# Two-layer hybrid trunk: FFNs, attention, depthwise convolution, gated embeddings

A Trainium2 kernel in Tile, and a series of changes to it. Each change is traced through the code, then its result is given.

The kernel keeps 256 tokens of the residual stream in two persistent tiles `h` and runs two layers, each with a first FFN, a mixer (sliding-window attention with sinks beside a 31-tap depthwise convolution), a second FFN and an embedding gate. Each `Unit` loads a block of weights by DMA into `raw` and splits it into `hi` and `lo` F32R tiles, and TensorE sums the three products of `triple` into PSUM. ScalarE does activations and copies, VectorE evacuates PSUM and runs the convolution taps, and GpSimd does the rotary products, masks and small statistics. Persistent tiles live in `cp`, weight rings in `wp`, working tiles in `wk` by tag, matmul outputs and the convolution sums in `ps`, transposes and the sums of `feature_r` in `pt`. Tile tracks every read and write of a tile, places the semaphores, and hands a tag's slots out in first-write order.

## The inputs

The reference program's inputs, by name, type and shape:

~~~text
x: float32 [1, 256, 1024]
p: float32 [2, 1, 256, 256]
positions: int32 [1, 256]
ffn1_norm: float32 [2, 1024]
ffn1_w_gate_up: float32 [2, 1024, 5632]
ffn1_w_down: float32 [2, 2816, 1024]
mix_norm: float32 [2, 1024]
w_in: float32 [2, 1024, 1792]
sinks: float32 [2, 8]
conv_w: float32 [2, 31, 512]
conv_b: float32 [2, 512]
conv_ln_g: float32 [2, 512]
conv_ln_b: float32 [2, 512]
attn_out_norm: float32 [2, 512]
conv_out_norm: float32 [2, 512]
w_out: float32 [2, 1024, 1024]
ffn2_norm: float32 [2, 1024]
ffn2_w_gate_up: float32 [2, 1024, 5632]
ffn2_w_down: float32 [2, 2816, 1024]
w_ple: float32 [2, 256, 1024]
ple_norm: float32 [2, 1024]
w_ple_gate: float32 [2, 1024, 1024]
final_norm: float32 [1024]
~~~

## The kernel

This version passes the check below.

~~~python
import math
from contextlib import ExitStack
import numpy as np
import concourse.bass as bass
import concourse.tile as tile
from concourse import mybir
from concourse._compat import with_exitstack
from concourse.masks import make_identity
F32 = mybir.dt.float32
F32R = mybir.dt.float32r
BF16 = mybir.dt.bfloat16
I32 = mybir.dt.int32
AF = mybir.ActivationFunctionType
ALU = mybir.AluOpType
PSUM = bass.MemoryType.PSUM
P = 128
D = 1024
KD = D // P
FF = 2816
FC = 256
NFC = FF // FC
DEPTH = 2
HD = 64
NH = 8
NKV = 2
G = 4
CH = 512
CW = 31
PLE = 256
EPS = 1e-6
NEG = -1e30
RING = 5
@with_exitstack
def hybrid_trunk_kernel(
    ctx: ExitStack,
    tc: tile.TileContext,
    x: bass.AP,
    p: bass.AP,
    positions: bass.AP,
    ffn1_norm: bass.AP,
    ffn1_w_gate_up: bass.AP,
    ffn1_w_down: bass.AP,
    mix_norm: bass.AP,
    w_in: bass.AP,
    sinks: bass.AP,
    conv_w: bass.AP,
    conv_b: bass.AP,
    conv_ln_g: bass.AP,
    conv_ln_b: bass.AP,
    attn_out_norm: bass.AP,
    conv_out_norm: bass.AP,
    w_out: bass.AP,
    ffn2_norm: bass.AP,
    ffn2_w_gate_up: bass.AP,
    ffn2_w_down: bass.AP,
    w_ple: bass.AP,
    ple_norm: bass.AP,
    w_ple_gate: bass.AP,
    final_norm: bass.AP,
    out: bass.AP,
):
    nc = tc.nc
    V, S, GP, T = nc.vector, nc.scalar, nc.gpsimd, nc.tensor
    cp = ctx.enter_context(tc.tile_pool(name="cp", bufs=1))
    wp = ctx.enter_context(tc.tile_pool(name="wp", bufs=RING))
    wk = ctx.enter_context(tc.tile_pool(name="wk", bufs=2))
    ps = ctx.enter_context(tc.tile_pool(name="ps", bufs=6, space=PSUM))
    pt = ctx.enter_context(tc.tile_pool(name="pt", bufs=2, space=PSUM))
    def bank():
        return ps.tile([P, 512], F32, tag="mm", name="bank")
    def tbank():
        return pt.tile([P, 512], F32, tag="tp", name="tbank")
    def wf(name="wf"):
        return wk.tile([P, 512], F32, tag="wf", name=name, bufs=8)
    def wr(name="wr"):
        return wk.tile([P, 512], F32R, tag="wr", name=name, bufs=10)
    def small(n, name="st", dt=F32):
        return wk.tile([P, n], dt, tag=f"st{n}", name=name, bufs=6)
    def split_lo(eng, lo, src, hi):
        eng.tensor_tensor(out=lo, in0=src, in1=hi.bitcast(F32), op=ALU.subtract)
    class Unit:
        def __init__(self, kc, n, parts, eng):
            self.kc, self.n, self.parts, self.eng = kc, n, parts, eng
            self.hi = self.lo = None
        def load(self):
            if self.hi is not None:
                return
            kc, n = self.kc, self.n
            raw = wp.tile([P, kc, n], F32, tag="raw", name="raw", bufs=3)
            hi = wp.tile([P, kc, n], F32R, tag="hi", name="hi")
            lo = wp.tile([P, kc, n], F32R, tag="lo", name="lo")
            for dst, src in self.parts:
                nc.sync.dma_start(dst(raw), src)
            step = max(1, kc // 2)
            for k0 in range(0, kc, step):
                sl = slice(k0, k0 + step)
                S.copy(hi[:, sl, :], raw[:, sl, :])
                split_lo(self.eng, lo[:, sl, :], raw[:, sl, :], hi[:, sl, :])
            self.hi, self.lo = hi, lo
    def rows(ap, k0, kn):
        return ap[k0 * P:(k0 + kn) * P, :].rearrange("(k p) n -> p k n", p=P)
    def unit_plain(w, k0, kn, c0, cn, eng=None):
        return Unit(kn, cn, [(lambda r: r, rows(w, k0, kn)[:, :, c0:c0 + cn])], eng or V)
    def unit_gu(w, j, k0, kn):
        c = j * FC
        return Unit(kn, 2 * FC, [
            (lambda r: r[:, :, 0:FC], rows(w, k0, kn)[:, :, c:c + FC]),
            (lambda r: r[:, :, FC:2 * FC], rows(w, k0, kn)[:, :, FF + c:FF + c + FC]),
        ], V)
    def unit_attn_rows(w, c0, cn, eng):
        def part(kv):
            src = w[kv * G * HD:(kv + 1) * G * HD, c0:c0 + cn].rearrange("(g d) n -> d g n", d=HD)
            return (lambda r: r[kv * HD:(kv + 1) * HD], src)
        return Unit(G, cn, [part(0), part(1)], eng)
    def triple(xh, xl, wh, wl):
        return [(xh, wh), (xh, wl), (xl, wh)]
    def mms(dst, terms, first=True, last=True):
        n = len(terms)
        for i, (a, b) in enumerate(terms):
            T.matmul(dst, a, b, start=first and i == 0, stop=last and i == n - 1)
    h = [cp.tile([P, D], F32, name=f"h{t}") for t in range(2)]
    def h_load(t):
        for c in range(2):
            nc.sync.dma_start(h[t][:, c * 512:(c + 1) * 512], x[0, t * P:(t + 1) * P, c * 512:(c + 1) * 512])
    h_load(0)
    ident = cp.tile([P, P], F32, name="ident")
    make_identity(nc, ident)
    ones = cp.tile([P, 1], F32, name="ones")
    GP.memset(ones, 1.0)
    mhalf = cp.tile([P, 1], F32, name="mhalf")
    GP.memset(mhalf, -0.5)
    halfpi = cp.tile([P, 1], F32, name="halfpi")
    GP.memset(halfpi, math.pi / 2)
    prow0 = cp.tile([16, P], F32, name="prow0")
    nc.sync.dma_start(prow0, ffn1_norm.rearrange("l (a b) -> (l a) b", b=P))
    h_load(1)
    NPR = 2 * (8 + 8 + 4 * 5)
    off = {}
    pcol = cp.tile([P, 16 + NPR], F32, name="pcol")
    def gain(l, name):
        o, n = off[name]
        return pcol[:, o + l * n:o + (l + 1) * n]
    off["ffn1"] = (0, 8)
    tb = tbank()
    T.transpose(tb[:, 0:16], prow0, ident[0:16, 0:16])
    V.tensor_copy(pcol[:, 0:16], tb[:, 0:16])
    def load_gains():
        prow = wf("prow")[0:NPR, 0:P]
        o = 0
        for name, ap in (("mix", mix_norm), ("ffn2", ffn2_norm), ("conv", conv_out_norm), ("cb", conv_b),
                         ("lg", conv_ln_g), ("lb", conv_ln_b)):
            n = ap.shape[1] // P
            GP.dma_start(prow[o:o + 2 * n, :], ap.rearrange("l (a b) -> (l a) b", b=P))
            off[name] = (16 + o, n)
            o += 2 * n
        off["attn"] = (16 + o, 4)
        for l in range(DEPTH):
            for kv in range(NKV):
                GP.dma_start(prow[o + 4 * l:o + 4 * l + 4, kv * HD:(kv + 1) * HD],
                             attn_out_norm[l, kv * G * HD:(kv + 1) * G * HD].rearrange("(g d) -> g d", d=HD))
        tb = tbank()
        T.transpose(tb[:, 0:NPR], prow, ident[0:NPR, 0:NPR])
        V.tensor_copy(pcol[:, 16:16 + NPR], tb[:, 0:NPR])
    def scratch():
        return wk.tile([P, D], BF16, tag="wf", name="scratch", bufs=8)
    def rms_r(ms, name="r"):
        e = small(1, "ms_eps")
        GP.tensor_scalar(out=e, in0=ms, scalar1=EPS, scalar2=None, op0=ALU.add)
        r = small(1, name)
        GP.tensor_tensor(out=r, in0=e, in1=mhalf, op=ALU.pow)
        return r
    def stats(t):
        ms = small(1, "ms")
        S.activation(scratch(), h[t], AF.Square, scale=1.0 / math.sqrt(D), accum_out=ms)
        return rms_r(ms)
    def bc(g, n=P):
        return g.unsqueeze(2).to_broadcast([P, g.shape[1], n])
    def transposed(t, g):
        xh = wk.tile([P, KD, P], F32R, tag=f"xh{t}", name=f"xh{t}", bufs=1)
        xl = wk.tile([P, KD, P], F32R, tag=f"xl{t}", name=f"xl{t}", bufs=1)
        for b in range(2):
            tb = tbank()
            for i in range(4):
                c = 4 * b + i
                T.transpose(tb[:, i * P:(i + 1) * P], h[t][:, c * P:(c + 1) * P], ident)
            src = tb.rearrange("q (k m) -> q k m", k=4)
            sl = slice(4 * b, 4 * b + 4)
            if g is not None:
                xg = wf("xg").rearrange("q (k m) -> q k m", k=4)
                V.tensor_tensor(out=xg, in0=src, in1=bc(g[:, sl]), op=ALU.mult)
                src = xg
            S.copy(xh[:, sl, :], src)
            split_lo(V, xl[:, sl, :], src, xh[:, sl, :])
        return xh, xl
    def run_ffn(l, wgu, wdn, gname, first=False):
        g = gain(l, gname)
        X, r = [None, None], [None, None]
        for t in range(2):
            X[t] = transposed(t, g)
            r[t] = stats(t)
        acc = [[bank() for _ in range(2)] for _ in range(2)]
        H1, HT, DN = {}, {}, {}
        def gu(j, t, us):
            b = bank()
            terms = []
            for k in range(KD):
                u = us[k // 4]
                terms += triple(X[t][0][:, k, :], X[t][1][:, k, :], u.hi[:, k % 4, :], u.lo[:, k % 4, :])
            mms(b, terms)
            s = wk.tile([P, FC], F32, tag="sg", name="sg", bufs=3)
            S.activation(s, b[:, 0:FC], AF.Silu, scale=r[t])
            o = wk.tile([P, FC], F32, tag="h1", name="h1", bufs=4)
            V.scalar_tensor_tensor(out=o, in0=b[:, FC:2 * FC], scalar=r[t], in1=s, op0=ALU.mult, op1=ALU.mult)
            H1[j, t] = o
        def tr(j):
            tb = tbank()
            for k in range(2):
                for t in range(2):
                    T.transpose(tb[:, k * 256 + t * P:k * 256 + (t + 1) * P], H1[j, t][:, k * P:(k + 1) * P], ident)
            hi, lo = wr("hT_hi"), wr("hT_lo")
            S.copy(hi, tb)
            split_lo(V, lo, tb, hi)
            HT[j] = (hi, lo)
        def dn(j, t):
            u = DN[j]
            hi, lo = HT[j]
            for n in range(2):
                terms = []
                for k in range(2):
                    sl = slice(k * 256 + t * P, k * 256 + (t + 1) * P)
                    ns = slice(n * 512, (n + 1) * 512)
                    terms += triple(hi[:, sl], lo[:, sl], u.hi[:, k, ns], u.lo[:, k, ns])
                mms(acc[t][n], terms, j == 0, j == NFC - 1)
        def epi(t):
            for n in range(2):
                ns = slice(n * 512, (n + 1) * 512)
                V.scalar_tensor_tensor(out=h[t][:, ns], in0=acc[t][n], scalar=0.5, in1=h[t][:, ns],
                                       op0=ALU.mult, op1=ALU.add)
        for j in range(NFC):
            us = [unit_gu(wgu, j, 0, 4), unit_gu(wgu, j, 4, 4)]
            for u in us:
                u.load()
            DN[j] = unit_plain(wdn, 2 * j, 2, 0, D)
            gu(j, 0, us)
            if j > 0:
                tr(j - 1)
            gu(j, 1, us)
            if first and j == 2:
                load_gains()
                rope_tables()
                mixer_consts()
            if j > 0 and j < NFC - 1:
                DN[j - 1].load()
                dn(j - 1, 0)
                if j < NFC - 2:
                    dn(j - 1, 1)
        a, b, c = NFC - 3, NFC - 2, NFC - 1
        DN[b].load()
        dn(b, 0)
        tr(c)
        dn(a, 1)
        DN[c].load()
        dn(c, 0)
        epi(0)
        dn(b, 1)
        dn(c, 1)
        epi(1)
    cos2 = [cp.tile([P, 16], F32, name=f"cos{t}") for t in range(2)]
    sin2 = [cp.tile([P, 16], F32, name=f"sin{t}") for t in range(2)]
    def rope_tables():
        ex = (-np.arange(0, 16, 2, dtype=np.float32) / np.float32(16)).astype(np.float32)
        inv = np.power(np.float32(500000.0), ex, dtype=np.float32)
        invt = cp.tile([P, 8], F32, name="invt")
        for i in range(8):
            GP.memset(invt[:, i:i + 1], float(inv[i]))
        c1 = 6.28125
        c2 = float(np.float32(round((2 * math.pi - c1) * 2 ** 20) / 2 ** 20))
        c3 = float(np.float32(2 * math.pi - c1 - c2))
        magic = 1.5 * 2 ** 23
        for t in range(2):
            pi_ = small(1, "pi", I32)
            GP.dma_start(pi_, positions[0, t * P:(t + 1) * P].rearrange("(a b) -> a b", b=1))
            pf = small(1, "pf")
            V.tensor_copy(pf, pi_)
            ang = small(8, "ang")
            V.tensor_scalar(out=ang, in0=invt, scalar1=pf, scalar2=None, op0=ALU.mult)
            n = small(8, "n")
            V.tensor_scalar(out=n, in0=ang, scalar1=1.0 / (2 * math.pi), scalar2=magic, op0=ALU.mult, op1=ALU.add)
            V.tensor_scalar(out=n, in0=n, scalar1=magic, scalar2=None, op0=ALU.subtract)
            for c in (c1, c2, c3):
                V.scalar_tensor_tensor(out=ang, in0=n, scalar=-c, in1=ang, op0=ALU.mult, op1=ALU.add)
            V.tensor_scalar(out=ang, in0=ang, scalar1=3.1415925, scalar2=-3.1415925, op0=ALU.min, op1=ALU.max)
            ab = small(8, "ab")
            V.tensor_scalar(out=n, in0=ang, scalar1=-1.0, scalar2=None, op0=ALU.mult)
            V.tensor_tensor(out=ab, in0=ang, in1=n, op=ALU.max)
            S.activation(sin2[t][:, 8:16], ang, AF.Sin)
            S.activation(cos2[t][:, 0:8], ab, AF.Sin, scale=-1.0, bias=halfpi)
            V.tensor_scalar(out=sin2[t][:, 0:8], in0=sin2[t][:, 8:16], scalar1=-1.0, scalar2=None, op0=ALU.mult)
            V.tensor_copy(cos2[t][:, 8:16], cos2[t][:, 0:8])
    masks = [cp.tile([P, 128 * (b + 1)], F32, name=f"mask{b}") for b in range(2)]
    kTz = [cp.tile([P, NKV, 256], F32R, name=f"kT{i}") for i in range(2)]
    vz = [[cp.tile([P, NKV, P], F32R, name=f"v{t}{i}") for i in range(2)] for t in range(2)]
    wconv = [cp.tile([P, 4, CW], F32, name=f"wconv{l}") for l in range(DEPTH)]
    sinkb = [cp.tile([P, NH], F32, name=f"sink{l}") for l in range(DEPTH)]
    def mixer_consts():
        GP.memset(masks[0], 0.0)
        GP.affine_select(masks[0], masks[0], pattern=[[-1, 128]], compare_op=ALU.is_ge, fill=NEG,
                         base=0, channel_multiplier=1)
        GP.memset(masks[1], 0.0)
        GP.affine_select(masks[1], masks[1], pattern=[[1, 256]], compare_op=ALU.is_gt, fill=NEG,
                         base=0, channel_multiplier=-1)
        GP.affine_select(masks[1], masks[1], pattern=[[-1, 256]], compare_op=ALU.is_ge, fill=NEG,
                         base=128, channel_multiplier=1)
        for i in range(2):
            GP.memset(kTz[i].bitcast(F32), 0.0)
            for t in range(2):
                GP.memset(vz[t][i].bitcast(F32), 0.0)
        for l in range(DEPTH):
            GP.dma_start(sinkb[l], sinks[l].partition_broadcast(P))
            cw = wf("cw")
            GP.dma_start(cw[0:CW, :], conv_w[l])
            tb = tbank()
            for c in range(4):
                T.transpose(tb[:, c * CW:(c + 1) * CW], cw[0:CW, c * P:(c + 1) * P], ident[0:CW, 0:CW])
            V.tensor_copy(wconv[l].rearrange("q c k -> q (c k)"), tb[:, 0:4 * CW])
    def feature_r(sq, n):
        tb = tbank()
        for c in range(4):
            T.matmul(tb[:, 0:1], sq[:, c * P:(c + 1) * P], ones, start=c == 0, stop=c == 3)
        ms = small(1, "ms")
        V.tensor_scalar(out=ms, in0=tb[:, 0:1], scalar1=1.0 / n, scalar2=None, op0=ALU.mult)
        return rms_r(ms)
    def mixer(l):
        g = gain(l, "mix")
        w = w_in[l]
        X, r, r8 = [None] * 2, [None] * 2, [None] * 2
        for t in range(2):
            X[t] = transposed(t, g)
            r[t] = stats(t)
            r8[t] = small(1, "r8")
            GP.tensor_scalar(out=r8[t], in0=r[t], scalar1=HD ** -0.5, scalar2=None, op0=ALU.mult)
        def proj(us, t, n, per):
            b = bank()
            terms = []
            for k in range(KD):
                u = us[k // per]
                terms += triple(X[t][0][:, k, :], X[t][1][:, k, :], u.hi[:, k % per, :], u.lo[:, k % per, :])
            mms(b[:, 0:n], terms)
            return b
        uca = [unit_plain(w, k, 4, 768, 512) for k in (0, 4)]
        ucg = [unit_plain(w, k, 4, 1280, 512) for k in (0, 4)]
        for u in uca + ucg:
            u.load()
        uT = [wk.tile([P, 4, P + t * (CW - 1)], F32, tag=f"uT{t}", name=f"uT{t}", bufs=1) for t in range(2)]
        for t in range(2):
            ca = proj(uca, t, 512, 4)
            cg = proj(ucg, t, 512, 4)
            sg = wf("sig")
            S.activation(sg, cg, AF.Sigmoid, scale=r[t])
            uu = wf("u")
            V.scalar_tensor_tensor(out=uu, in0=ca, scalar=r[t], in1=sg, op0=ALU.mult, op1=ALU.mult)
            tb = tbank()
            for c in range(4):
                T.transpose(tb[:, c * P:(c + 1) * P], uu[:, c * P:(c + 1) * P], ident)
            tv = tb.rearrange("q (c m) -> q c m", c=4)
            S.copy(uT[t][:, :, t * (CW - 1):], tv)
            if t == 0:
                S.copy(uT[1][:, :, 0:CW - 1], tv[:, :, P - CW + 1:P])
        ukv = unit_plain(w, 0, 8, 512, 256, GP)
        uq = [unit_plain(w, k, 4, 0, 512, GP) for k in (0, 4)]
        qT = [None, None]
        ukv.load()
        for u in uq:
            u.load()
        for t in range(2):
            bkv = proj([ukv], t, 256, 8)
            k_ = wk.tile([P, NKV, HD], F32, tag="k", name="k", bufs=2)
            S.activation(k_, bkv[:, 0:128].rearrange("q (a b) -> q a b", a=NKV), AF.Copy, scale=r[t])
            for kv in range(NKV):
                cs = slice(kv * HD, (kv + 1) * HD)
                src = bkv[:, 128 + kv * HD:128 + (kv + 1) * HD]
                S.activation(vz[t][0][:, kv, cs], src, AF.Copy, scale=r[t])
                V.scalar_tensor_tensor(out=vz[t][1][:, kv, cs], in0=src, scalar=r[t],
                                       in1=vz[t][0][:, kv, cs].bitcast(F32), op0=ALU.mult, op1=ALU.subtract)
            rope(k_, NKV, t)
            tb = tbank()
            T.transpose(tb[:, 0:P], k_.rearrange("q a b -> q (a b)"), ident)
            for kv in range(NKV):
                rs = slice(kv * HD, (kv + 1) * HD)
                hi = kTz[0][rs, kv, t * P:(t + 1) * P]
                S.copy(hi, tb[rs, 0:P])
                split_lo(V, kTz[1][rs, kv, t * P:(t + 1) * P], tb[rs, 0:P], hi)
        for t in range(2):
            bq = proj(uq, t, 512, 4)
            q_ = wf("q")
            S.activation(q_.rearrange("q (g a d) -> q a g d", g=G, a=NKV),
                         bq.rearrange("q (a g d) -> q a g d", g=G, a=NKV), AF.Copy, scale=r8[t])
            rope(q_.rearrange("q (n d) -> q n d", d=HD), NH, t)
            tb = tbank()
            for c in range(4):
                T.transpose(tb[:, c * P:(c + 1) * P], q_[:, c * P:(c + 1) * P], ident)
            hi, lo = wr("q_hi"), wr("q_lo")
            S.copy(hi, tb)
            split_lo(V, lo, tb, hi)
            qT[t] = (hi, lo)
        uwa = [unit_attn_rows(w_out[l], n * 512, 512, GP) for n in range(2)]
        for u in uwa:
            u.load()
        AT, rA = [None] * 2, [None] * 2
        for b in range(2):
            nk = P * (b + 1)
            m = small(NH, "m")
            pr = []
            for gg in range(G):
                sb = bank()
                cs = slice(gg * P, (gg + 1) * P)
                kh, kl = (kTz[0], kTz[1])
                if b == 0:
                    kh, kl = kh[:, :, 0:P], kl[:, :, 0:P]
                mms(sb[:, 0:NKV * nk], triple(qT[b][0][:, cs], qT[b][1][:, cs], kh, kl))
                sm = wf("sm")
                for kv in range(NKV):
                    hh = kv * G + gg
                    ks = slice(kv * nk, (kv + 1) * nk)
                    V.tensor_tensor_reduce(out=sm[:, ks], in0=sb[:, ks], in1=masks[b], scale=1.0,
                                           scalar=sinkb[l][:, hh:hh + 1], op0=ALU.add, op1=ALU.max,
                                           accum_out=m[:, hh:hh + 1])
                pr.append(sm)
            nm = small(NH, "nm")
            V.tensor_scalar(out=nm, in0=m, scalar1=-1.0, scalar2=None, op0=ALU.mult)
            es = small(NH, "es")
            V.tensor_tensor(out=es, in0=sinkb[l], in1=m, op=ALU.subtract)
            S.activation(es, es, AF.Exp)
            den = small(NH, "den")
            for gg in range(G):
                for kv in range(NKV):
                    hh = kv * G + gg
                    ks = slice(kv * nk, (kv + 1) * nk)
                    S.activation(pr[gg][:, ks], pr[gg][:, ks], AF.Exp, bias=nm[:, hh:hh + 1],
                                 accum_out=den[:, hh:hh + 1])
            V.tensor_tensor(out=den, in0=den, in1=es, op=ALU.add)
            V.reciprocal(den, den)
            for gg in range(G):
                for kv in range(NKV):
                    hh = kv * G + gg
                    ks = slice(kv * nk, (kv + 1) * nk)
                    S.activation(pr[gg][:, ks], pr[gg][:, ks], AF.Copy, scale=den[:, hh:hh + 1])
            terms = []
            for kc in range(b + 1):
                for kv in range(NKV):
                    tb = tbank()
                    for gg in range(G):
                        T.transpose(tb[:, gg * P:(gg + 1) * P],
                                    pr[gg][:, kv * nk + kc * P:kv * nk + (kc + 1) * P], ident)
                    hi, lo = wr("p_hi"), wr("p_lo")
                    S.copy(hi, tb)
                    split_lo(V, lo, tb, hi)
                    terms += triple(vz[kc][0][:, kv, :], vz[kc][1][:, kv, :], hi, lo)
            ob = bank()
            mms(ob, terms)
            sq = wf("sq")
            S.activation(sq, ob, AF.Square)
            a = wf("a")
            V.tensor_tensor(out=a.rearrange("q (k m) -> q k m", k=4), in0=ob.rearrange("q (k m) -> q k m", k=4),
                            in1=bc(gain(l, "attn")), op=ALU.mult)
            hi, lo = wr("a_hi"), wr("a_lo")
            S.copy(hi, a)
            split_lo(GP, lo, a, hi)
            AT[b] = (hi, lo)
            rA[b] = feature_r(sq, CH)
        def out_rows(us, F, t, rr):
            for n in range(2):
                b = bank()
                terms = []
                for k in range(4):
                    cs = slice(k * P, (k + 1) * P)
                    terms += triple(F[0][:, cs], F[1][:, cs], us[n].hi[:, k, :], us[n].lo[:, k, :])
                mms(b, terms)
                ns = slice(n * 512, (n + 1) * 512)
                V.scalar_tensor_tensor(out=h[t][:, ns], in0=b, scalar=rr, in1=h[t][:, ns],
                                       op0=ALU.mult, op1=ALU.add)
        for t in range(2):
            out_rows(uwa, AT[t], t, rA[t])
        up = unit_plain(w_ple[l], 0, 2, 0, D, GP)
        up.load()
        uwc = [unit_plain(w_out[l], 4, 4, n * 512, 512, GP) for n in range(2)]
        for u in uwc:
            u.load()
        cb = gain(l, "cb")
        def conv(t):
            acc = bank()
            y = wk.tile([P, 512], F32, tag="y", name="y", bufs=1)
            for s in range(CW):
                for c in range(4):
                    ws = wconv[l][:, c, CW - 1 - s:CW - s]
                    if t == 0:
                        cs, src = slice(c * P + s, (c + 1) * P), uT[0][:, c, 0:P - s]
                    else:
                        cs, src = slice(c * P, (c + 1) * P), uT[1][:, c, CW - 1 - s:CW - 1 - s + P]
                    if s == 0:
                        V.tensor_scalar(out=acc[:, cs], in0=src, scalar1=ws, scalar2=cb[:, c:c + 1],
                                        op0=ALU.mult, op1=ALU.add)
                    else:
                        dst = acc if s < CW - 1 else y
                        V.scalar_tensor_tensor(out=dst[:, cs], in0=src, scalar=ws, in1=acc[:, cs],
                                               op0=ALU.mult, op1=ALU.add)
            if t == 0:
                v = slice(0, CW - 1)
                V.tensor_copy(y.rearrange("q (c m) -> q c m", c=4)[:, :, v],
                              acc.rearrange("q (c m) -> q c m", c=4)[:, :, v])
            return y
        e = ple(l, up)
        CT, rB = [None] * 2, [None] * 2
        for t in range(2):
            y = conv(t)
            tb = tbank()
            for c in range(4):
                T.transpose(tb[:, c * P:(c + 1) * P], y[:, c * P:(c + 1) * P], ident)
            bs = small(6, "bs")
            V.bn_stats(bs, tb)
            mv = small(2, "mv")
            V.bn_aggr(mv, bs)
            rs = rms_r(mv[:, 1:2])
            yn = wf("yn")
            V.tensor_scalar(out=yn, in0=tb, scalar1=mv[:, 0:1], scalar2=rs, op0=ALU.subtract, op1=ALU.mult)
            tb = tbank()
            for c in range(4):
                T.transpose(tb[:, c * P:(c + 1) * P], yn[:, c * P:(c + 1) * P], ident)
            co = wf("co")
            for c in range(4):
                cs = slice(c * P, (c + 1) * P)
                S.activation(co[:, cs], tb[:, cs], AF.Silu, scale=gain(l, "lg")[:, c:c + 1],
                             bias=gain(l, "lb")[:, c:c + 1])
            sq = wf("sq")
            S.activation(sq, co, AF.Square)
            a = wf("a")
            V.tensor_tensor(out=a.rearrange("q (k m) -> q k m", k=4), in0=co.rearrange("q (k m) -> q k m", k=4),
                            in1=bc(gain(l, "conv")), op=ALU.mult)
            hi, lo = wr("c_hi"), wr("c_lo")
            S.copy(hi, a)
            split_lo(V, lo, a, hi)
            CT[t] = (hi, lo)
            rB[t] = feature_r(sq, CH)
        for t in range(2):
            out_rows(uwc, CT[t], t, rB[t])
        return e
    def rope(q, n, t):
        c3 = cos2[t].unsqueeze(1).to_broadcast([P, n, 16])
        s3 = sin2[t].unsqueeze(1)
        t1 = wk.tile([P, NH, 16], F32, tag="rp1", name="rp1", bufs=2)[:, 0:n, :]
        t2 = wk.tile([P, NH, 16], F32, tag="rp2", name="rp2", bufs=2)[:, 0:n, :]
        GP.tensor_tensor(out=t1, in0=q[:, :, 0:16], in1=c3, op=ALU.mult)
        GP.tensor_tensor(out=t2[:, :, 0:8], in0=q[:, :, 8:16], in1=s3[:, :, 0:8].to_broadcast([P, n, 8]), op=ALU.mult)
        GP.tensor_tensor(out=t2[:, :, 8:16], in0=q[:, :, 0:8], in1=s3[:, :, 8:16].to_broadcast([P, n, 8]), op=ALU.mult)
        GP.tensor_tensor(out=q[:, :, 0:16], in0=t1, in1=t2, op=ALU.add)
    def bcast_row(ap):
        b = wk.tile([P, D], F32, tag="brow", name="brow", bufs=1)
        GP.dma_start(b, ap.partition_broadcast(P))
        return b
    def ple(l, up):
        pn = bcast_row(ple_norm[l])
        e = [cp.tile([P, D], F32, tag=f"e{t}", name=f"e{t}") for t in range(2)]
        for t in range(2):
            pin = wk.tile([P, PLE], F32, tag="pin", name="pin", bufs=2)
            GP.dma_start(pin, p[l, 0, t * P:(t + 1) * P, :])
            tb = tbank()
            for k in range(2):
                T.transpose(tb[:, k * P:(k + 1) * P], pin[:, k * P:(k + 1) * P], ident)
            hi, lo = wr("pe_hi"), wr("pe_lo")
            S.copy(hi[:, 0:256], tb[:, 0:256])
            split_lo(V, lo[:, 0:256], tb[:, 0:256], hi[:, 0:256])
            ms2 = small(2, "ms2")
            bb = []
            for n in range(2):
                b = bank()
                ns = slice(n * 512, (n + 1) * 512)
                terms = []
                for k in range(2):
                    cs = slice(k * P, (k + 1) * P)
                    terms += triple(hi[:, cs], lo[:, cs], up.hi[:, k, ns], up.lo[:, k, ns])
                mms(b, terms)
                S.activation(scratch()[:, ns], b, AF.Square, scale=1.0 / math.sqrt(D), accum_out=ms2[:, n:n + 1])
                bb.append(b)
            ms = small(1, "ms")
            GP.tensor_tensor(out=ms, in0=ms2[:, 0:1], in1=ms2[:, 1:2], op=ALU.add)
            rr = rms_r(ms)
            for n in range(2):
                ns = slice(n * 512, (n + 1) * 512)
                V.scalar_tensor_tensor(out=e[t][:, ns], in0=bb[n], scalar=rr, in1=pn[:, ns],
                                       op0=ALU.mult, op1=ALU.mult)
        return e
    def gate(l, e):
        w = w_ple_gate[l]
        X = [transposed(t, None) for t in range(2)]
        us = {}
        for n in range(2):
            for kk in range(2):
                us[n, kk] = unit_plain(w, 4 * kk, 4, n * 512, 512)
                us[n, kk].load()
            for t in range(2):
                b = bank()
                terms = []
                for k in range(KD):
                    u = us[n, k // 4]
                    terms += triple(X[t][0][:, k, :], X[t][1][:, k, :], u.hi[:, k % 4, :], u.lo[:, k % 4, :])
                mms(b, terms)
                ns = slice(n * 512, (n + 1) * 512)
                sg = wf("gsig")
                S.activation(sg, b, AF.Sigmoid)
                V.tensor_tensor(out=sg, in0=sg, in1=e[t][:, ns], op=ALU.mult)
                V.tensor_tensor(out=h[t][:, ns], in0=sg, in1=h[t][:, ns], op=ALU.add)
    for l in range(DEPTH):
        run_ffn(l, ffn1_w_gate_up[l], ffn1_w_down[l], "ffn1", l == 0)
        e = mixer(l)
        run_ffn(l, ffn2_w_gate_up[l], ffn2_w_down[l], "ffn2")
        gate(l, e)
    fn = bcast_row(final_norm)
    for t in range(2):
        r = stats(t)
        for n in range(2):
            ns = slice(n * 512, (n + 1) * 512)
            o = wf("o")
            V.scalar_tensor_tensor(out=o, in0=h[t][:, ns], scalar=r, in1=fn[:, ns], op0=ALU.mult, op1=ALU.mult)
            nc.sync.dma_start(out[0, t * P:(t + 1) * P, ns], o)
_INS = ['x', 'p', 'positions', 'ffn1_norm', 'ffn1_w_gate_up', 'ffn1_w_down', 'mix_norm', 'w_in', 'sinks',
        'conv_w', 'conv_b', 'conv_ln_g', 'conv_ln_b', 'attn_out_norm', 'conv_out_norm', 'w_out', 'ffn2_norm',
        'ffn2_w_gate_up', 'ffn2_w_down', 'w_ple', 'ple_norm', 'w_ple_gate', 'final_norm']
_OUTS = [((1, 256, 1024), 'float32')]
def kernel(**inputs):
    import numpy as _np
    import concourse.bacc as _bacc
    import concourse.tile as _tile
    from concourse import mybir as _mybir
    from concourse.bass_utils import run_bass_kernel_spmd as _run
    nc = _bacc.Bacc("TRN2", target_bir_lowering=False, num_devices=1)
    arrays, args = {}, []
    for name in _INS:
        a = _np.ascontiguousarray(inputs[name])
        arrays[f"in_{name}_dram"] = a
        args.append(nc.dram_tensor(f"in_{name}_dram", a.shape, _mybir.dt.from_np(a.dtype), kind="ExternalInput").ap())
    for i, (shape, dtype) in enumerate(_OUTS):
        dt = _mybir.dt.from_np(_np.dtype(dtype))
        args.append(nc.dram_tensor(f"out_{i}_dram", shape, dt, kind="ExternalOutput").ap())
    with _tile.TileContext(nc) as tc:
        hybrid_trunk_kernel(tc, *args)
    r = _run(nc, [arrays], core_ids=[0])
    got = tuple(r.results[0][f"out_{i}_dram"] for i in range(len(_OUTS)))
    return got[0]
~~~

## The check

Each version is built for the chip and then run in the instruction-level simulator with its race detector on. The run must end, and the outputs must be finite and agree with the reference within bounds. A version can fail by a data race (a PSUM bank conflict among them), a semaphore race, a deadlock, NaN or inf, wrong values, a read of memory that it has not written, or a refusal by the build. The simulator fills memory that was never written with NaN and refuses most reads of bytes that still belong to an earlier tile. Tile gives a tile its slot at its first write; tiles of one tag take their slots in the order in which the code first writes them, while other ready work may be reordered; a deadlock over slots is found when the kernel is built.

## Change 1, to the kernel above

~~~diff
--- before.py
+++ after.py
@@ -161,8 +161,7 @@
         tb = tbank()
         T.transpose(tb[:, 0:NPR], prow, ident[0:NPR, 0:NPR])
         V.tensor_copy(pcol[:, 16:16 + NPR], tb[:, 0:NPR])
-    def scratch():
-        return wk.tile([P, D], BF16, tag="wf", name="scratch", bufs=8)
+    junk = cp.tile([P, D], BF16, name="junk")
     def rms_r(ms, name="r"):
         e = small(1, "ms_eps")
         GP.tensor_scalar(out=e, in0=ms, scalar1=EPS, scalar2=None, op0=ALU.add)
@@ -171,7 +170,7 @@
         return r
     def stats(t):
         ms = small(1, "ms")
-        S.activation(scratch(), h[t], AF.Square, scale=1.0 / math.sqrt(D), accum_out=ms)
+        S.activation(junk, h[t], AF.Square, scale=1.0 / math.sqrt(D), accum_out=ms)
         return rms_r(ms)
     def bc(g, n=P):
         return g.unsqueeze(2).to_broadcast([P, g.shape[1], n])
@@ -579,7 +578,7 @@
                     cs = slice(k * P, (k + 1) * P)
                     terms += triple(hi[:, cs], lo[:, cs], up.hi[:, k, ns], up.lo[:, k, ns])
                 mms(b, terms)
-                S.activation(scratch()[:, ns], b, AF.Square, scale=1.0 / math.sqrt(D), accum_out=ms2[:, n:n + 1])
+                S.activation(junk[:, ns], b, AF.Square, scale=1.0 / math.sqrt(D), accum_out=ms2[:, n:n + 1])
                 bb.append(b)
             ms = small(1, "ms")
             GP.tensor_tensor(out=ms, in0=ms2[:, 0:1], in1=ms2[:, 1:2], op=ALU.add)
~~~

The change replaces the `scratch()` tiles, which took slots of tag `wf`, with one persistent BF16 tile `junk` in pool `cp` as the discarded output of the Square activations. Two things are to be checked: whether every later use of `junk` only overwrites values that nothing reads, and whether `cp`, `wp` and `wk` together still fit in a partition of SBUF with `junk` added.

`junk` is the output of `S.activation(junk, h[t], AF.Square, ...)` in `stats`, called 14 times over the kernel, and of `S.activation(junk[:, ns], b, AF.Square, ...)` in `ple`, run eight times. The sums that are used leave through `accum_out` into `ms` and `ms2`. All 22 writes come from ScalarE into one tile, so each overwrites only discarded squares.

Sizes per partition are rounded up to 32 bytes. `wp` has 3 + 5 + 5 slots of 8,192 bytes: 106,496. `cp` had 28,960, of which `h`, `e`, `kTz` and `vz` are 24,576; `junk` adds 1,024 × 2, giving 31,008. `wk` has `wf` 16,384, `wr` 20,480, the `xh` and `xl` tags 16,384, `sg` and `h1` 7,168, `brow` 4,096, `uT0` and `uT1` 4,576, and 7,936 for `y`, `pin`, `rp1`, `rp2`, `k` and the small tags: 77,024. Dropping `scratch` frees nothing, because `wf` keeps its eight slots.

The Trainium skill's page "SBUF — State Buffer" leaves about 208 KiB usable, 212,992 bytes. The sum is 214,528, so `wk`, opened third, lacks more than 1,500 bytes and cannot be placed.

Verdict: the build refuses it.

Result: the version was refused by the build.

~~~text
ValueError: Not enough space for pool "wk" with 75.21875 kb per partition, max_allocated=0 in MemoryType.SB. There was 73.5625 kb per partition left
  Pool allocated at kernel.py:66
  line 644, in kernel: hybrid_trunk_kernel(tc, *args)
~~~

## Change 2, to the kernel above

~~~diff
--- before.py
+++ after.py
@@ -161,8 +161,7 @@
         tb = tbank()
         T.transpose(tb[:, 0:NPR], prow, ident[0:NPR, 0:NPR])
         V.tensor_copy(pcol[:, 16:16 + NPR], tb[:, 0:NPR])
-    def scratch():
-        return wk.tile([P, D], BF16, tag="wf", name="scratch", bufs=8)
+    junk = cp.tile([P, D], BF16, name="junk")
     def rms_r(ms, name="r"):
         e = small(1, "ms_eps")
         GP.tensor_scalar(out=e, in0=ms, scalar1=EPS, scalar2=None, op0=ALU.add)
@@ -171,7 +170,7 @@
         return r
     def stats(t):
         ms = small(1, "ms")
-        S.activation(scratch(), h[t], AF.Square, scale=1.0 / math.sqrt(D), accum_out=ms)
+        S.activation(junk, h[t], AF.Square, scale=1.0 / math.sqrt(D), accum_out=ms)
         return rms_r(ms)
     def bc(g, n=P):
         return g.unsqueeze(2).to_broadcast([P, g.shape[1], n])
@@ -300,6 +299,7 @@
     masks = [cp.tile([P, 128 * (b + 1)], F32, name=f"mask{b}") for b in range(2)]
     kTz = [cp.tile([P, NKV, 256], F32R, name=f"kT{i}") for i in range(2)]
     vz = [[cp.tile([P, NKV, P], F32R, name=f"v{t}{i}") for i in range(2)] for t in range(2)]
+    uT = [cp.tile([P, 2, CW - 1 + 256], F32, name=f"uT{e}") for e in range(2)]
     wconv = [cp.tile([P, 4, CW], F32, name=f"wconv{l}") for l in range(DEPTH)]
     sinkb = [cp.tile([P, NH], F32, name=f"sink{l}") for l in range(DEPTH)]
     def mixer_consts():
@@ -311,6 +311,8 @@
                          base=0, channel_multiplier=-1)
         GP.affine_select(masks[1], masks[1], pattern=[[-1, 256]], compare_op=ALU.is_ge, fill=NEG,
                          base=128, channel_multiplier=1)
+        for e in range(2):
+            GP.memset(uT[e][:, :, 0:CW - 1], 0.0)
         for i in range(2):
             GP.memset(kTz[i].bitcast(F32), 0.0)
             for t in range(2):
@@ -339,7 +341,7 @@
             r[t] = stats(t)
             r8[t] = small(1, "r8")
             GP.tensor_scalar(out=r8[t], in0=r[t], scalar1=HD ** -0.5, scalar2=None, op0=ALU.mult)
-        def proj(us, t, n, per):
+        def proj(us, t, n, per, bank=bank):
             b = bank()
             terms = []
             for k in range(KD):
@@ -489,25 +491,22 @@
         cb = gain(l, "cb")
         def conv(t):
             acc = bank()
-            y = wk.tile([P, 512], F32, tag="y", name="y", bufs=1)
-            for s in range(CW):
-                for c in range(4):
-                    ws = wconv[l][:, c, CW - 1 - s:CW - s]
+            y = wf("y")
+            for c in range(4):
+                cs = slice(c * P, (c + 1) * P)
+                wc = wconv[l][:, c, :]
+                V.tensor_scalar(out=acc[:, cs], in0=uT[t][:, c, t * (CW - 1):], scalar1=wc[:, CW - 1:CW],
+                                scalar2=cb[:, c:c + 1], op0=ALU.mult, op1=ALU.add)
+                for s in range(1, CW):
                     if t == 0:
-                        cs, src = slice(c * P + s, (c + 1) * P), uT[0][:, c, 0:P - s]
+                        os_, src = slice(c * P + s, (c + 1) * P), uT[0][:, c, 0:P - s]
                     else:
-                        cs, src = slice(c * P, (c + 1) * P), uT[1][:, c, CW - 1 - s:CW - 1 - s + P]
-                    if s == 0:
-                        V.tensor_scalar(out=acc[:, cs], in0=src, scalar1=ws, scalar2=cb[:, c:c + 1],
-                                        op0=ALU.mult, op1=ALU.add)
-                    else:
-                        dst = acc if s < CW - 1 else y
-                        V.scalar_tensor_tensor(out=dst[:, cs], in0=src, scalar=ws, in1=acc[:, cs],
-                                               op0=ALU.mult, op1=ALU.add)
-            if t == 0:
-                v = slice(0, CW - 1)
-                V.tensor_copy(y.rearrange("q (c m) -> q c m", c=4)[:, :, v],
-                              acc.rearrange("q (c m) -> q c m", c=4)[:, :, v])
+                        os_, src = cs, uT[1][:, c, CW - 1 - s:CW - 1 - s + P]
+                    dst = acc if s < CW - 1 else y
+                    V.scalar_tensor_tensor(out=dst[:, os_], in0=src, scalar=wc[:, CW - 1 - s:CW - s],
+                                           in1=acc[:, os_], op0=ALU.mult, op1=ALU.add)
+                if t == 0:
+                    V.tensor_copy(y[:, c * P:c * P + CW - 1], acc[:, c * P:c * P + CW - 1])
             return y
         e = ple(l, up)
         CT, rB = [None] * 2, [None] * 2
@@ -579,7 +578,7 @@
                     cs = slice(k * P, (k + 1) * P)
                     terms += triple(hi[:, cs], lo[:, cs], up.hi[:, k, ns], up.lo[:, k, ns])
                 mms(b, terms)
-                S.activation(scratch()[:, ns], b, AF.Square, scale=1.0 / math.sqrt(D), accum_out=ms2[:, n:n + 1])
+                S.activation(junk[:, ns], b, AF.Square, scale=1.0 / math.sqrt(D), accum_out=ms2[:, n:n + 1])
                 bb.append(b)
             ms = small(1, "ms")
             GP.tensor_tensor(out=ms, in0=ms2[:, 0:1], in1=ms2[:, 1:2], op=ALU.add)
~~~

The change adds persistent `junk` and `uT` tiles to `cp`, moves `y` to tag `wf`, runs `conv` channel by channel and gives `proj` a `bank` parameter. Two things are to be checked: whether all pools fit in SBUF with the new `cp` tiles beside the remaining `wk` tiles, and whether the `uT` that `conv` reads is the one `mixer` fills, with matching shape.

Each new `uT` in `cp` is `[P, 2, CW - 1 + 256]` F32: 2 × 286 × 4 = 2,288 bytes, rounded up to 2,304, so the pair takes 4,608. `junk` takes 2,048. On top of the 28,960 bytes already in `cp` that makes 35,616. `wp` needs 13 slots of 8,192 bytes, 106,496. `wk` loses the 2,048 of tag `y`, since `y` now shares the eight `wf` slots, and comes from 77,024 to 74,976; tags `uT0` and `uT1`, 4,576 bytes, are still in that figure.

The three pools ask for 217,088 bytes. The Trainium skill's page "SBUF — State Buffer" gives about 208 KiB usable, 212,992 bytes, so `wk`, opened last of the three, is more than 4,000 bytes short.

`mixer` still binds its own `uT = [wk.tile([P, 4, P + t * (CW - 1)], ...) ...]`, and `conv` is nested in `mixer`, so `conv` reads that filled tile, with four channel blocks and 128 or 158 columns. Shapes and indices agree there. The `cp` pair, of which `mixer_consts` clears the first 30 columns, still occupies its space, and the build stops at placing `wk`.

Verdict: the build refuses it.

Result: the version was refused by the build.

~~~text
ValueError: Not enough space for pool "wk" with 73.21875 kb per partition, max_allocated=0 in MemoryType.SB. There was 69.0625 kb per partition left
  Pool allocated at kernel.py:66
  line 644, in kernel: hybrid_trunk_kernel(tc, *args)
~~~

## Change 3, to the kernel above

~~~diff
--- before.py
+++ after.py
@@ -161,8 +161,7 @@
         tb = tbank()
         T.transpose(tb[:, 0:NPR], prow, ident[0:NPR, 0:NPR])
         V.tensor_copy(pcol[:, 16:16 + NPR], tb[:, 0:NPR])
-    def scratch():
-        return wk.tile([P, D], BF16, tag="wf", name="scratch", bufs=8)
+    junk = cp.tile([P, D], BF16, name="junk")
     def rms_r(ms, name="r"):
         e = small(1, "ms_eps")
         GP.tensor_scalar(out=e, in0=ms, scalar1=EPS, scalar2=None, op0=ALU.add)
@@ -171,7 +170,7 @@
         return r
     def stats(t):
         ms = small(1, "ms")
-        S.activation(scratch(), h[t], AF.Square, scale=1.0 / math.sqrt(D), accum_out=ms)
+        S.activation(junk, h[t], AF.Square, scale=1.0 / math.sqrt(D), accum_out=ms)
         return rms_r(ms)
     def bc(g, n=P):
         return g.unsqueeze(2).to_broadcast([P, g.shape[1], n])
@@ -489,25 +488,22 @@
         cb = gain(l, "cb")
         def conv(t):
             acc = bank()
-            y = wk.tile([P, 512], F32, tag="y", name="y", bufs=1)
-            for s in range(CW):
-                for c in range(4):
-                    ws = wconv[l][:, c, CW - 1 - s:CW - s]
+            y = wf("y")
+            for c in range(4):
+                cs = slice(c * P, (c + 1) * P)
+                wc = wconv[l][:, c, :]
+                V.tensor_scalar(out=acc[:, cs], in0=uT[t][:, c, t * (CW - 1):], scalar1=wc[:, CW - 1:CW],
+                                scalar2=cb[:, c:c + 1], op0=ALU.mult, op1=ALU.add)
+                for s in range(1, CW):
                     if t == 0:
-                        cs, src = slice(c * P + s, (c + 1) * P), uT[0][:, c, 0:P - s]
+                        os_, src = slice(c * P + s, (c + 1) * P), uT[0][:, c, 0:P - s]
                     else:
-                        cs, src = slice(c * P, (c + 1) * P), uT[1][:, c, CW - 1 - s:CW - 1 - s + P]
-                    if s == 0:
-                        V.tensor_scalar(out=acc[:, cs], in0=src, scalar1=ws, scalar2=cb[:, c:c + 1],
-                                        op0=ALU.mult, op1=ALU.add)
-                    else:
-                        dst = acc if s < CW - 1 else y
-                        V.scalar_tensor_tensor(out=dst[:, cs], in0=src, scalar=ws, in1=acc[:, cs],
-                                               op0=ALU.mult, op1=ALU.add)
-            if t == 0:
-                v = slice(0, CW - 1)
-                V.tensor_copy(y.rearrange("q (c m) -> q c m", c=4)[:, :, v],
-                              acc.rearrange("q (c m) -> q c m", c=4)[:, :, v])
+                        os_, src = cs, uT[1][:, c, CW - 1 - s:CW - 1 - s + P]
+                    dst = acc if s < CW - 1 else y
+                    V.scalar_tensor_tensor(out=dst[:, os_], in0=src, scalar=wc[:, CW - 1 - s:CW - s],
+                                           in1=acc[:, os_], op0=ALU.mult, op1=ALU.add)
+                if t == 0:
+                    V.tensor_copy(y[:, c * P:c * P + CW - 1], acc[:, c * P:c * P + CW - 1])
             return y
         e = ple(l, up)
         CT, rB = [None] * 2, [None] * 2
@@ -579,7 +575,7 @@
                     cs = slice(k * P, (k + 1) * P)
                     terms += triple(hi[:, cs], lo[:, cs], up.hi[:, k, ns], up.lo[:, k, ns])
                 mms(b, terms)
-                S.activation(scratch()[:, ns], b, AF.Square, scale=1.0 / math.sqrt(D), accum_out=ms2[:, n:n + 1])
+                S.activation(junk[:, ns], b, AF.Square, scale=1.0 / math.sqrt(D), accum_out=ms2[:, n:n + 1])
                 bb.append(b)
             ms = small(1, "ms")
             GP.tensor_tensor(out=ms, in0=ms2[:, 0:1], in1=ms2[:, 1:2], op=ALU.add)
~~~

The change replaces `scratch()` with a persistent `junk` tile, moves `y` from its own tag to `wf`, and makes `conv` finish all taps of one channel block before the next. Two things are to be checked: whether every column of `y` receives its full tap sum in the new order, and whether the pools fit in SBUF with `junk` added and tag `y` gone.

For each `c`, one `V.tensor_scalar` writes all 128 columns of `acc[:, cs]` with tap 0 and the bias, from columns 0 to 127 of `uT[0]` or 30 to 157 of `uT[1]`. Taps 1 to 29 add into `acc`, and tap 30 writes `y`. For `t == 1` every tap covers 128 columns, so all of `y` is written. For `t == 0` tap `s` starts at column `s`: tap 30 writes columns 30 to 127 of `y`, and the copy brings columns 0 to 29, whose last tap is at most 29 and already in `acc`. The blocks share no column, so their order is free, and tracked reads and writes of `acc` order the taps within one.

Per partition, `junk` raises `cp` from 28,960 to 31,008 bytes, and losing tag `y` lowers `wk` from 77,024 to 74,976. With 106,496 in `wp` the sum stays 212,480, that of the kernel above, which was built, and below the limit of about 208 KiB on the Trainium skill's page "SBUF — State Buffer".

In `wf`, `y` is read by four transposes before `yn` is written, so its slot is released without waiting on a later `wf` tile.

Verdict: it passes the check.

Result: the version passed the check.

## Change 4, on top of change 3

~~~diff
--- before.py
+++ after.py
@@ -30,6 +30,8 @@
 EPS = 1e-6
 NEG = -1e30
 RING = 5
+NWF = 7
+CONV_LATER = 600
 @with_exitstack
 def hybrid_trunk_kernel(
     ctx: ExitStack,
@@ -64,10 +66,12 @@
     cp = ctx.enter_context(tc.tile_pool(name="cp", bufs=1))
     wp = ctx.enter_context(tc.tile_pool(name="wp", bufs=RING))
     wk = ctx.enter_context(tc.tile_pool(name="wk", bufs=2))
-    ps = ctx.enter_context(tc.tile_pool(name="ps", bufs=6, space=PSUM))
+    ps = ctx.enter_context(tc.tile_pool(name="ps", bufs=2, space=PSUM))
     pt = ctx.enter_context(tc.tile_pool(name="pt", bufs=2, space=PSUM))
     def bank():
-        return ps.tile([P, 512], F32, tag="mm", name="bank")
+        return ps.tile([P, 512], F32, tag="mm", name="bank", bufs=2)
+    def abank():
+        return ps.tile([P, 512], F32, tag="acc", name="abank", bufs=4)
     def tbank():
         return pt.tile([P, 512], F32, tag="tp", name="tbank")
     def wf(name="wf"):
~~~

The change cuts tag `mm` in pool `ps` from six slots to two, defines `abank()` with four slots of tag `acc`, and adds constants `NWF` and `CONV_LATER`. Two things are to be checked: whether `ca` with `cg`, and `bb` in `ple`, can progress with the `mm` slots available, and whether the four `acc` tiles of `run_ffn` and the tile of `gu` can obtain the slots they need.

In `mixer`, `ca` and `cg` hold two tiles of tag `mm` until the Sigmoid has read `cg` and the `scalar_tensor_tensor` into `uu` has read `ca`. In `ple`, `bb` holds two until the products into `e[t]` have read them, and `rr`, which those need, comes from the two Squares of those same tiles. Two slots let both places progress.

`run_ffn` takes `acc = [[bank() for _ in range(2)] for _ in range(2)]`, and `gu` takes `b = bank()`. All are of tag `mm`; the four slots of `acc` belong to `abank()`. In first-write order come the four `gu` tiles of `j` = 0 and 1, each freed by its Silu and product. Then `dn(0, 0)` gives both slots to `acc[0][0]` and `acc[0][1]`, and `dn(0, 1)` needs `acc[1][0]` with none free.

The two holders are last read by `epi(0)`, after `dn(c, 0)` with `c` = 10. That needs `HT[10]`, made from the outputs of `gu(10, 0)` and `gu(10, 1)`, whose tiles stand behind `acc[1][0]` in the tag. So `acc[1][0]` waits for `epi(0)`, `epi(0)` waits for `gu(10, ...)`, and that waits behind `acc[1][0]`: the circle closes.

Verdict: it deadlocks.

Result: the version deadlocked.

~~~text
DeadlockException: Deadlock detected!
Tile brow_6343 (needed by I-6344, InstDMACopy from kernel.py::558) is waiting for a slot of tag 'brow' (without tag= or offset=, a tile's tag is its name) of pool 'wk' (bufs=1); all of that tag's slots are held by brow_2276.
Tile pin_6347 (needed by I-6348, InstDMACopy from kernel.py::565) is waiting for a slot of tag 'pin' (without tag= or offset=, a tile's tag is its name) of pool 'wk' (bufs=2); all of that tag's slots are held by pin_2280, pin_2314.
Tile bank_164 (needed by I-347, InstMatmult from kernel.py::124) is waiting for a slot of tag 'mm' of pool 'ps' (bufs=2); all of that tag's slots are held by bank_162, bank_163.
[cut]
~~~

## Change 5, on top of change 3

~~~diff
--- before.py
+++ after.py
@@ -161,7 +161,8 @@
         tb = tbank()
         T.transpose(tb[:, 0:NPR], prow, ident[0:NPR, 0:NPR])
         V.tensor_copy(pcol[:, 16:16 + NPR], tb[:, 0:NPR])
-    junk = cp.tile([P, D], BF16, name="junk")
+    def scratch():
+        return wk.tile([P, D], BF16, tag="wf", name="scratch", bufs=8)
     def rms_r(ms, name="r"):
         e = small(1, "ms_eps")
         GP.tensor_scalar(out=e, in0=ms, scalar1=EPS, scalar2=None, op0=ALU.add)
@@ -170,7 +171,7 @@
         return r
     def stats(t):
         ms = small(1, "ms")
-        S.activation(junk, h[t], AF.Square, scale=1.0 / math.sqrt(D), accum_out=ms)
+        S.activation(scratch(), h[t], AF.Square, scale=1.0 / math.sqrt(D), accum_out=ms)
         return rms_r(ms)
     def bc(g, n=P):
         return g.unsqueeze(2).to_broadcast([P, g.shape[1], n])
@@ -575,7 +576,7 @@
                     cs = slice(k * P, (k + 1) * P)
                     terms += triple(hi[:, cs], lo[:, cs], up.hi[:, k, ns], up.lo[:, k, ns])
                 mms(b, terms)
-                S.activation(junk[:, ns], b, AF.Square, scale=1.0 / math.sqrt(D), accum_out=ms2[:, n:n + 1])
+                S.activation(scratch()[:, ns], b, AF.Square, scale=1.0 / math.sqrt(D), accum_out=ms2[:, n:n + 1])
                 bb.append(b)
             ms = small(1, "ms")
             GP.tensor_tensor(out=ms, in0=ms2[:, 0:1], in1=ms2[:, 1:2], op=ALU.add)
~~~

The change removes the persistent `junk` tile and again gives each Square activation that wrote `junk` a BF16 `scratch()` tile from tag `wf`, which now also holds `y`. Two things are to be checked: whether the eight `wf` slots, granted in first-write order, always free up for `scratch`, `y`, `yn` and `co`, and whether a BF16 `[P, D]` tile fits a slot of that tag.

Each `scratch()` tile is written by one Square whose result leaves through `accum_out`, so its slot is free when that activation ends. `y` is read by four transposes before `yn` is written, and `yn` by the next four before `co`. `co` is read to make `sq` and `a`; `sq` then goes to `feature_r`, and `a` to `S.copy` and `split_lo`, whose outputs are of tag `wr`. That chain holds at most three `wf` tiles at once for one `t`.

The widest hold is in the attention: four `sm` tiles stay in `pr`, because `nm` needs the maxima of all eight heads, and their transposes feed `p_hi` and `p_lo` of tag `wr`. Four of eight slots are then taken, and releasing them needs no later `wf` tile. Elsewhere `sig` waits for `u`, and no other `wf` tile waits for a later one. The oldest holders therefore always finish, and the next first write gets its slot.

A `[P, D]` BF16 tile is 1,024 × 2 = 2,048 bytes per partition, and a `[P, 512]` F32 tile is 512 × 4 = 2,048, both with `bufs=8`. The tag keeps its 16,384 bytes, `wk` stays at 74,976, and `cp` falls by 2,048 from the version it starts from, so the pools fit.

Verdict: it passes the check.

Result: the version passed the check.
